# A change to a kernel

A Trainium2 kernel in raw Bass for eight cores. Each change is traced through the code before it is run; then its result is given, and at the end why.

## The inputs

From the reference program:

~~~python
D_MODEL = 1024
BATCH = 4
SEQ = 4096
DEPTH = 1
HEAD_DIM = 64
HEADS_PER_GROUP = D_MODEL // 128
ATT_GROUPS = ((128, 1), (512, 4), (2048, 16))
N_ATT_GROUPS = len(ATT_GROUPS)
N_ATT_HEADS = N_ATT_GROUPS * HEADS_PER_GROUP
ATT_WIDTH = N_ATT_HEADS * HEAD_DIM
ATT_OUT_WIDTH = HEADS_PER_GROUP * HEAD_DIM
ROT_DIM = HEAD_DIM // 4
ROPE_THETA = 500000.0
Q_BLOCK = 128
POOL_WINDOWS = (2, 4, 8, 16)
POOL_GROUPS = len(POOL_WINDOWS)
POOL_GROUP_WIDTH = D_MODEL // 8
POOL_WIDTH = POOL_GROUPS * POOL_GROUP_WIDTH
IN_WIDTH = 3 * ATT_WIDTH + POOL_WIDTH + 2 * D_MODEL
D_FF = -(-8 * D_MODEL // (3 * 256)) * 256
NORM_EPS = 1e-6
kernel_name = "hybrid_dilated_attn_pool_gated_block"
def setup_inputs(seed: int = 0) -> dict:
    key = jax.random.key(seed)
    ks = jax.random.split(key, 16)
    f32 = jnp.float32
    def dense(k, shape, fan_in):
        return jax.random.normal(k, shape, f32) * (fan_in ** -0.5)
    def gain(k, shape):
        return jnp.ones(shape, f32) + 0.02 * jax.random.normal(k, shape, f32)
    return {
        "x": jax.random.normal(ks[0], (BATCH, SEQ, D_MODEL), f32),
        "norm_mix": gain(ks[1], (DEPTH, D_MODEL)),
        "w_in": dense(ks[2], (DEPTH, D_MODEL, IN_WIDTH), D_MODEL),
        "w_pool_group": dense(ks[3], (DEPTH, POOL_GROUPS, POOL_GROUP_WIDTH, POOL_GROUP_WIDTH), POOL_GROUP_WIDTH),
        "pool_scale": gain(ks[4], (DEPTH, POOL_WIDTH)),
        "w_att_branch": dense(ks[5], (DEPTH, ATT_OUT_WIDTH, D_MODEL), ATT_OUT_WIDTH),
        "w_pool_branch": dense(ks[6], (DEPTH, POOL_WIDTH, D_MODEL), POOL_WIDTH),
        "w_out": dense(ks[7], (DEPTH, D_MODEL, D_MODEL), D_MODEL),
        "norm_ffn": gain(ks[8], (DEPTH, D_MODEL)),
        "w_ffn_gate": dense(ks[9], (DEPTH, D_MODEL, D_FF), D_MODEL),
        "w_ffn_up": dense(ks[10], (DEPTH, D_MODEL, D_FF), D_MODEL),
        "w_ffn_down": dense(ks[11], (DEPTH, D_FF, D_MODEL), D_FF),
        "norm_final": gain(ks[12], (D_MODEL,)),
    }
~~~

## The kernel

This version passes the check below. Parts that the changes do not touch are left out, as marked.

~~~python
import numpy as np
import concourse.bass as bass
import concourse.mybir as mybir
from concourse.bass_utils import run_bass_kernel_spmd
from contextlib import ExitStack
from dataclasses import dataclass, field
F32 = mybir.dt.float32
BF16 = mybir.dt.bfloat16
ALU = mybir.AluOpType
AF = mybir.ActivationFunctionType
D = 1024
S = 4096
NT = 2048
DFF = 2816
NJ = 22
EPS = 1e-6
GROUPS = ((128, 1), (512, 4), (2048, 16))
NBLK = (17, 20, 32)
BASE = 16512
UT_H, UT_O, ATT = 0, 8192, 16384
CST, MSK, ONE = 20480, 20608, 21120
A0 = 21248
QK_OFF = (A0, A0 + 3744, A0 + 7968)
V_OFF = (A0 + 2112, A0 + 6048, A0 + 11040)
ACC = A0 + 14112
WP = A0 + 18208
PT = A0 + 21280
RP, RPS, RT1, RT2 = A0 + 22816, A0 + 23584, A0 + 24352, A0 + 24736
TABO = A0 + 25120
NTMP = A0 + 28864
WP2 = A0 + 29888
POOLT = (WP2, A0 + 2048, A0 + 1024, A0)
MERGED, HT4, HT5 = A0 + 3744, A0 + 11936, A0 + 18208
SIG, M12, RING = ACC, ACC + 2048, (TABO, TABO + 2208)
WO = (A0 + 3072, A0 + 24352, A0 + 26656, A0 + 28864, A0 + 29376, A0 + 30912, A0 + 31424, MSK)
ACTT, RS2 = 8192, 19456
FT, SQ2 = ACC, A0
WGU = (TABO, A0 + 3744, A0 + 5792)
WD = (A0 + 7840, A0 + 28192)
SIL = A0 + 10656
OST = (A0 + 27168, A0 + 27680, A0 + 2048, A0 + 2560)
LQK = (4224, 4608, 6144)
TOFF = (0, 2112, 4416)
PIECES = ((2048, 512), (2560, 512), (3072, 512), (3584, 512), (1536, 512), (1024, 512), (512, 512), (0, 512))
LAG, TURN = 15, 5
ADDS = dict(
    one=dict(one=1), vones=dict(vones=1),
    sqa=dict(sq_a=1), sqd=dict(sq_d=1), norm=dict(filled=1, root=2, u=8),
    qk=dict(filled=1, out_a=1), va=dict(filled=1, out_a=1), vd=dict(filled=1, out_d=1),
    gather=dict(rin=32, rps=80), turn=dict(rt=3), back=dict(rout=16, rope=32),
    scores=dict(scored=1, exp=1, masked=1), wsum=dict(summed=1), acc=dict(acc=1), div=dict(den=3, att=2),
    zhalo=dict(filled=1, out_a=4), z=dict(filled=1, out_a=1), zedge=dict(zedge=1), poolmm=dict(filled=1, out_a=1),
    pool=dict(pool=0), gate=dict(filled=1), tanh=dict(out_a=1), yp=dict(filled=1, out_d=1),
    light=dict(branched=1, gm=2), branches=dict(branched=2, gm=3),
    ht=dict(htin=64), zw=dict(zw=16),
    out=dict(outd=1, ht=1), sumsq=dict(sq2a=1), addsq=dict(sq2d=1), mean=dict(stat=1), root2=dict(root2=2),
    ft=dict(ft=1), gu=dict(fg=1, fu=1, sil=1, actt=1), down=dict(downd=1, ht=1), sq7=dict(sq7=1),
    mean2=dict(stat=1), fin=dict(fin=1), hg=dict(hg=1), hgmul=dict(hgm=1))
EMPTIED = dict(norm=("root", 1), qk=("out_a", 0), va=("out_a", 0), vd=("out_d", 0), scores=("exp", 0), acc=("acc", 0),
               zhalo=("out_a", 0), z=("out_a", 0), poolmm=("out_a", 0), tanh=("out_a", 0), yp=("out_d", 0),
               light=("gm", 1), yA=("gm", 2), yP=("gm", 1), out=("ht", 0), root2=("root2", 1), down=("ht", 0),
               sil=("sil", 0), actt=("actt", 0))
# ... lines 63 to 78 left out
class Plan:
    def __init__(self):
        self.order, self.count = [], dict.fromkeys((s for a in ADDS.values() for s in a), 0)
# ... lines 82 to 85 left out
        self.n_item, self.since, self.need, self.even = 0, 0, 1, None
# ... lines 87 to 101 left out
    def put(self, kind, banks=(), **kw):
        it = Item(kind, banks=tuple(banks), **kw)
        it.held = tuple(self.stood[b] for b in it.banks if self.stood[b] is not None)
        for sem, k in ADDS.get(kind, {}).items():
            self.count[sem] += k
        it.at = {**self.count, **self.marks}
        for b in it.banks:
            self.stood[b] = (kind, it)
        self.order.append(it)
        return it
    def emptied_by(self, it, kind, by):
        for b in it.banks:
            if self.stood[b] is not None and self.stood[b][1] is it:
                self.stood[b] = (kind, by)
    def take(self):
        b = 8 - self.nbanks + self.nbank % self.nbanks if self.nbanks > 2 else 4 + self.nbank % 2
        self.nbank += 1
        return (b,)
    def tile(self, u, typ, m, part="own", src=None):
        return lambda: self.put("qk", self.take(), u=u, c=typ, m=m, part=part, src=self.source(src))
    def vtile(self, u, blocks, src=None, on_act=False):
        def emit():
            on_dve = u < 2 and not on_act
            it = self.put("vd" if on_dve else "va", self.take(), u=u, ref=blocks, src=self.source(src))
            self.marks["v_d" if on_dve else "v_a", u] = self.count["out_d" if on_dve else "out_a"]
            return it
        return emit
    def side_by_side(self, items):
        for item in items:
            self.run(item)
        items = self.order[-len(items):]
        for it in items:
            it.side = items
    def source(self, src):
        return self.normed[src] if isinstance(src, int) else src
    def halo(self, u, m=0, src=None):
        return self.tile(u, 1, m, "halo", src)
    def unit_items(self, u):
        items = [self.tile(u, typ, m) for typ in range(2) for m in range(4)]
        items += [self.halo(u, m) for m in range(4 if u % 3 == 2 else 1)]
        blocks = v_blocks(u % 3)
        return items + [self.vtile(u, blocks[b:b + 4]) for b in range(0, len(blocks), 4)], len(items)
    def pair_mode(self, on):
        self.nbanks, self.nbank = 2 if on else 4, 0
    def finish_due(self):
        if self.due and self.norm_q:
            self.put_div()
        self.due = False
    def put_div(self):
        sp, c = self.norm_q.pop(0)
        self.put("div", u=sp, c=c)
    def scores(self, u, s, k=0):
        it = self.put("scores", (0, 1) if k == 0 else (6, 7), u=u, m=s, k=k, c=self.nstep % 3)
        self.nstep += 1
        self.pend.append(it)
    def weighted(self):
        sc = self.pend.pop(0)
        s = sc.m
        self.put("wsum", () if s % 2 else (2, 3), u=sc.u, m=s, ref=sc)
        if s % 2:
            acc = self.put("acc", u=sc.u, m=s // 2)
            self.stood[2] = self.stood[3] = ("acc", acc)
            if sc.u % 3 == 2 and s == 7:
                self.norm_q += [(sc.u // 3, c) for c in range(4)]
    def do_step(self):
        self.finish_due()
        if self.nbanks == 2:
            while self.pend:
                self.weighted()
            for k in range(2):
                self.scores(*self.steps.pop(0), k)
            self.since, self.need = 0, 3
        else:
            if len(self.pend) > 1:
                self.weighted()
            u, s = self.steps.pop(0)
            self.scores(u, s)
            self.since, self.need = 0, 1 + s % 2 if self.even is None else self.even
        self.due = True
    def turn(self):
        _, u, j = self.turns.pop(0)
        self.put("turn", u=u, m=j)
        if j == 3:
            self.put("back", u=u)
    def finish_turns(self):
        while self.turns:
            self.turn()
    def run(self, item, u_done=None):
        it = item()
        self.n_item += 1
        if u_done is not None:
            self.to_gather.append(u_done)
        if self.to_gather and not self.turns:
            v = self.to_gather.pop(0)
            self.put("gather", u=v)
            self.turns += [(self.n_item + TURN + (j if v else 0), v, j) for j in range(4)]
            self.ready[v] = self.n_item + (LAG if v else 14)
        while self.turns and self.turns[0][0] <= self.n_item:
            self.turn()
        self.since += 1
        if self.since == 2:
            self.finish_due()
        if self.since >= self.need and self.steps:
            r = self.ready[self.steps[0][0]]
            if r is not None and r <= self.n_item:
                if self.steps[0] == (0, 0):
                    self.pair_mode(True)
                self.do_step()
        return it
    def retire(self, u):
        while self.steps and self.steps[0][0] <= u:
            self.do_step()
        while self.pend and self.pend[0].u <= u:
            self.weighted()
    def squares(self, i, c0=0, c1=8, half=-1):
        out = []
        for c in range(c0, c1):
            on_dve = c % 2 if half >= 0 else False
            out.append(self.put("sqd" if on_dve else "sqa", m=i, c=c, k=half))
        return out
    def norm(self, i, sq, half=-1):
        self.normed[i] = self.put("norm", self.take(), m=i, k=half, ref=sq, after=self.normed[i - 2] if i > 1 else None)
        if i == 5:
            self.marks["u5"] = self.count["u"]
        return self.normed[i]
    def front(self):
# ... lines 228 to 238 left out
        def half_items(h, src):
            return [self.tile(0, typ, h, "half", src) for typ in range(2)] + [self.vtile(0, b0[2 * h:2 * h + 2], src)]
        def of(u, m):
            return [self.tile(u, 0, m, src=m), self.tile(u, 1, m, src=m),
                    self.vtile(u, b0[4 * m:4 * m + 4] if u == 0 else b1[m:16:4], m, u == 0)]
        def squares(i):
            sq[i] = self.squares(i)
        def norm(i):
            self.norm(i, sq[i])
            if i < 4:
                for k in range(2):
                    self.put("x", m=i + 3, k=k)
# ... lines 251 to 281 left out
        self.put("tab", u=1)
        self.run(a[2])
        self.run(a[5])
        norm(4)
        squares(5)
        self.side_by_side(b[0:2] + b[3:5])
        self.run(self.halo(0, 0, 4), 0)
        for k in range(2):
            self.put("x", m=7, k=k)
        self.run(b[2])
        self.run(b[5])
        norm(5)
        self.run(self.vtile(0, b0[16:17], 4, True))
        squares(6)
        self.run(self.halo(1, 0, 4), 1)
        self.run(self.vtile(1, b1[16:20], 4, True))
        self.pair_mode(False)
        far = [self.tile(2, typ, m) for typ in range(2) for m in range(4)]
        far += [self.halo(2, m, 7 - m) for m in (3, 2)]
        far += [self.vtile(2, b2[k:k + 4]) for k in range(0, 16, 4)]
        far += [self.halo(2, m, 7 - m) for m in (1, 0)]
# ... lines 303 to 322 left out
            if u + 3 < 12:
                self.put("wp", u=u + 3)
            if u == 9:
                for gz in range(3):
                    self.put("zw", c=gz)
            if u == 10:
                self.put("zw", c=3)
                self.put("wpg")
    def pooled(self, z):
        while any(p.m == z.m for p in self.b1_pend):
            self.pool_mm()
        k = z.c + 2 + (2 if z.m == 0 else 0)
        self.count["pool"] += k
        p = self.put("pool", c=z.c, m=z.m, n=k, ref=z, after=self.pre_at.get(z.m))
        self.b1_pend.append(p)
        self.pooled_at[z.c, z.m] = p
    def pool_mm(self):
        p = self.b1_pend.pop(0)
        self.pre_at[p.m] = self.put("poolmm", self.take(), c=p.c, m=p.m, ref=p)
        self.marks["poolt"] = self.count["out_a"]
    def z_item(self, gz, tg):
        def emit():
            if len(self.b1_pend) > 2:
                self.pool_mm()
            it = self.put("z", self.take(), c=gz, m=tg, after=self.edge_at.get(gz))
            if tg < 3:
                self.edge_at[gz] = self.put("zedge", c=gz, m=tg, ref=it)
            self.late.append(it)
            return it
        return emit
    def tanh(self, g):
        self.tanh_at[g.m, g.k] = self.put("tanh", m=g.m, k=g.k, ref=g)
        self.emptied_by(g, "tanh", self.tanh_at[g.m, g.k])
    def gate_item(self, n, held=None):
        def emit():
            g = self.put("gate", self.take(), m=n // 2, k=n % 2)
            if held is None:
                self.tanh(g)
            else:
                held.append(g)
            return g
        return emit
    def yp_item(self, it, bank=None):
        def emit():
            self.yp_at[it] = self.put("yp", (bank,) if bank else self.take(), m=it)
        return emit
    def merge_front(self):
        self.retire(8)
        items, nqk = self.unit_items(11)
        for item in items[8:12] + items[16:20]:
            self.run(item)
        self.finish_turns()
        self.pair_mode(False)
        self.put("zhalo", self.take())
        self.late, self.b1_pend, self.pooled_at, self.pre_at = [], [], {}, {}
        late = self.late
        self.put("gates", c=0)
        self.put("ab", c=0)
        self.put("pb", c=0)
        own, vown = items[0:8], items[12:16]
        for item in own[0:4]:
            self.run(item)
        self.retire(9)
        z = [self.z_item(gz, tg) for gz in (3, 2, 1, 0) for tg in range(4)]
        self.later = []
        g = self.g = [self.gate_item(n, self.later if 8 <= n < 12 else None) for n in range(16)]
        mix = [x_ for k in range(4) for x_ in (own[4 + k], z[k])] + [x_ for k in range(4) for x_ in (vown[k], z[4 + k])]
        mix += [x_ for k in range(4) for x_ in (g[k], z[8 + k])] + [x_ for k in range(3) for x_ in (z[12 + k], g[4 + k])]
        mix += [z[15]]
        self.even = 3
        for k, item in enumerate(mix):
            prev = late.pop(0) if late else None
            done = self.run(item, 11 if item is own[7] else None)
            if item is vown[3]:
                self.wp_last = done
            if prev:
                self.pooled(prev)
            if k == 18:
                self.finish_turns()
                self.put("gates", c=1)
                self.put("ab", c=1)
                self.put("pb", c=1)
            if self.steps and self.steps[0][0] == 11:
                self.even = 0
        left = [g[7]]
        while late:
            self.run(left.pop(0))
            self.pooled(late.pop(0))
        while self.b1_pend or self.steps:
            if self.steps:
                self.do_step()
            if self.b1_pend:
                self.pool_mm()
            if left:
                left.pop(0)()
        self.put("gates", c=2)
        while self.pend:
            self.weighted()
        for it in range(4):
            self.yp_item(it)()
        self.put("pb", c=2)
    def gates(self, it):
        s = it % 2
        gs = [self.put("gate", (4 * s + k,), m=it, k=k) for k in range(2)]
        for g in gs:
            self.tanh(g)
    def branches(self, it):
        s = it % 2
        b = self.branch_at[it] = self.put("branches", (4 * s + 2, 4 * s + 3), m=it)
        self.stood[4 * s + 2], self.stood[4 * s + 3] = ("yA", b), ("yP", b)
# ... lines 433 to 438 left out
        for it in range(32):
# ... lines 440 to 475 left out
    def sumsq(self, c, m, n, k, end=7):
        self.put("sumsq", c=c, m=m, n=n, k=k, ref=self.ht_at[c, m], after=self.sqf_at[c % 2] if c else None)
        if c:
            add = self.sqf_at[c % 2] = self.put("addsq", c=c, m=m, n=n, k=k, part="end" if c == end else "",
                                                after=self.sqo_at[k])
            if c == end:
                self.summed_at = add
# ... lines 483 to 486 left out
        for tg in range(4):
# ... lines 488 to 504 left out
    def mean(self, k, bank):
        self.stat_at = self.sqo_at[k] = self.put("mean", (bank,), k=k, src=self.summed_at)
    def root2(self, k):
        m = self.stat[k] if self.stat else self.stat_at
        self.root_at[k] = self.put("root2", k=k, ref=m, after=self.ft_at[k])
        self.emptied_by(m, "root2", self.root_at[k])
    def put_ft(self, m, c):
        self.ft_at[m % 2] = self.put("ft", m=m, c=c, ref=self.root_at[m % 2])
    stat = None
    def norm_parts(self, tg0):
        self.stat = [None, None]
        def squares(tg, c):
            for x_ in (c, c + 1):
                self.sumsq(x_, tg0 + tg, 512, tg)
        def sums(tg):
            self.mean(tg, 4 + tg)
            self.stat[tg] = self.stat_at
        return [x_ for tg in range(2) for x_ in [lambda tg=tg, c=c: squares(tg, c) for c in range(0, 8, 2)]
                + [lambda tg=tg: sums(tg)]]
# ... lines 524 to 556 left out
        for tg in range(2):
# ... lines 558 to 561 left out
        def fin():
            dc, t0, n, r = fin_q.pop(0)
            self.fin_at[r.k] = self.put("fin", c=dc, m=t0, n=n, ref=r, k=fk[0])
            fk[0] += 1
        def roots(pi, t0, n):
            m = self.sqo_at[0] = self.put("mean2", (pi % 2,), k=pi, n=n, src=self.summed_at)
            r = self.put("root2", k=pi % 2, n=n, ref=m, src=self.fin_at[pi % 2])
            self.emptied_by(m, "root2", r)
            if pi < 3:
                fin_q.extend((dc, t0, n, r) for dc in range(8))
            return r
# ... lines 573 to 594 left out
    def __init__(self, eng):
        self.eng, self.met = eng, {}
    def wait_ge(self, sem, value):
        if value > self.met.get(id(sem), 0):
            self.met[id(sem)] = value
            self.eng.wait_ge(sem, value)
def held_value(held):
    kind, it = held
    sem, early = EMPTIED[kind]
    return sem, it.at[sem] - early
class Memory:
    def __init__(self, nc, es):
        self.nc, self.es, self.nview = nc, es, 0
        def dram(name, shape, dt=F32, kind="ExternalInput"):
            return nc.dram_tensor(name, list(shape), dt, kind=kind).ap()
# ... lines 610 to 615 left out
        ps_s = es.enter_context(nc.psum_tensor("ps_s", [128, 1024], F32))
        ps_o = es.enter_context(nc.psum_tensor("ps_o", [128, 1024], F32))
        ps_p = es.enter_context(nc.psum_tensor("ps_p", [128, 2048], F32))
# ... lines 619 to 632 left out
        self.vs = [bf("v", V_OFF[g], NBLK[g] * 192).rearrange("p (b k) -> p b k", k=192) for g in range(3)]
        self.acc2 = f32("acc", ACC, 4096).rearrange("p (e t) -> p e t", e=2)
        self.pts = [bf("pt", PT + 512 * i, 1024) for i in range(3)]
        self.rp, self.rps, self.rt1, self.rt2 = bf("rp", RP, 1536), bf("rps", RPS, 1536), f32("rt", RT1, 384), f32("rt", RT2, 384)
        self.ntm = [f32("ntm", NTMP + 512 * i, 512) for i in range(2)]
        self.zw = [bf("zw", WP + 512 * gz, 1024).rearrange("p (c n) -> p c n", c=8) for gz in range(4)]
        self.wpgv = bf("wpgs", WP + 2048, 512)
        self.zbuf = [[f32("zbuf", (2 * i + k) * 528, 528) for k in range(2)] for i in range(4)]
        self.tab2 = [f32("ta", 4224 + 528 * i, 528) for i in range(2)]
        self.t16 = f32("t16", 5280, 16)
        self.pre = [bf("pre", 5296 + i * 256, 512) for i in range(4)]
        self.poolt = [bf("poolt", o, 2048) for o in POOLT]
        self.merged = bf("merged", MERGED, 8 * 2048).rearrange("p (c t) -> p c t", c=8)
        self.gate_w = [[bf(("ga", "gp")[k], o + 512 * k, 1024).rearrange("p (c n) -> p c n", c=8) for k in range(2)] for o in RING]
        self.branch_w = [[bf(("ab", "pb")[k], o + 1024 + 256 * k, 512).rearrange("p (c n) -> p c n", c=4) for k in range(2)] for o in RING]
        self.sig = [[f32("sig", SIG + (2 * i + k) * 512, 512) for k in range(2)] for i in range(2)]
        self.m12 = [[f32("m12", M12 + (2 * i + k) * 512, 512) for k in range(2)] for i in range(2)]
        self.sigl = [[f32("sigl", o + 512 * k, 512) for k in range(2)]
                     for o in (6320, 3168, 2112, 1056, 0, 4224, MERGED + 2048, MERGED + 3072)]
# ... lines 652 to 668 left out
    def f32(self, name, off, n):
        return self._at(name, off, n, F32)
    def bf(self, name, off, n):
        return self._at(name, off, n, BF16)
    def _at(self, name, off, n, dt):
        self.nview += 1
        return self.nc.alloc_sbuf_tensor_at(f"{name}_{self.nview}", [128, n], dt, offset=BASE + 4 * off)[:, :]
    def semaphores(self, names):
        for n in names:
            self.sem[n] = self.es.enter_context(self.nc.semaphore(n))
    def u_of(self, i, half=-1):
        t0, n = PIECES[i]
        if half >= 0:
            t0, n = t0 + 256 * half, 256
        return self.uth[:, :, t0:t0 + n] if t0 < 2048 else self.uto[:, :, t0 - 2048:t0 - 2048 + n]
    def x_of(self, i, half=-1):
        return self.piece[i] if half < 0 else self.half[half]
DMA_SEMS = ["cst"] + [f"x{i}" for i in range(8)] + [f"x{i}b" for i in range(8)] + ["msk", "wpg", "rin", "rps", "rout", "rope", "zw", "htin"] + \
# ... lines 687 to 689 left out
def x_landed(i, c=0, half=-1):
    if i == 0:
        return "x0b" if half == 1 else "x0"
    return f"x{i}b" if c >= 4 else f"x{i}"
def tile_of(w, o, c, n):
    return w[:, o:o + c * n].rearrange("p (c n) -> p c n", c=c)
def v_blocks(g):
    d = GROUPS[g][1]
    own = [(b, "own", b // (16 // d) + 128 * d * (b % (16 // d))) for b in range(16)]
    return own + [(16 + r, "halo", 2048 - 128 * d + r) for r in range(d)]
def step_blocks(g, s):
    if g == 1:
        r, q0 = s // 2, 2 * (s % 2)
        return [(4 * r + q, 4 * r + q - 1 if q else 16 + r) for q in (q0, q0 + 1)]
    if g == 0:
        return [(b, b - 1 if b else 16) for b in (2 * s, 2 * s + 1)]
    return [(b, 16 + b) for b in (2 * s, 2 * s + 1)]
def mask_of(mskv, g, s):
    o = 0 if g == 2 else (256 if (s == 0 or (g == 1 and s % 2 == 0)) else 512)
    return mskv[:, o:o + 512].unsqueeze(1).broadcast_to([128, 2, 512])
def own_dst(ap, d, m):
    if d == 1:
        return ap[:, 512 * m:512 * m + 512]
    w = 512 // d
    return ap.rearrange("p (r i) -> p r i", r=d)[:, :, w * m:w * m + w]
def by_residue(ap, d):
    return ap if d == 1 else ap.rearrange("p (i r) -> p r i", r=d)
def chunk_view(ap, g, m):
    if g == 0:
        return ap[:, :, 512 * m:512 * m + 512]
    if g == 1:
        return ap[:, :, m:2048:4]
    return ap.rearrange("p e (i r) -> p e r i", r=16)[:, :, 4 * m:4 * m + 4, :]
def chunk_cont(ap, g):
    return ap.rearrange("p (e r i) -> p e r i", e=2, r=4) if g == 2 else ap.rearrange("p (e t) -> p e t", e=2)
def qk_source(it):
    d = GROUPS[it.u % 3][1]
    if it.part == "half":
        return 128 * it.c, "own", 256 * it.m, 256
    if it.part == "own":
        return 128 * it.c, "own", 512 * it.m, 512
    if d == 16:
        return 128, "halo", 512 * it.m, 512
    return 128, "halo", 2048 - 128 * d, 128 * d
def qk_dest(qk, it):
    d = GROUPS[it.u % 3][1]
    if it.part == "half":
        return qk[:, 2048 * it.c + 256 * it.m:2048 * it.c + 256 * it.m + 256]
    if it.part == "own":
        return own_dst(qk[:, 2048 * it.c:2048 * it.c + 2048], d, it.m)
    if d == 16:
        return own_dst(qk[:, 4096:6144], d, it.m)
    return qk[:, 4096:4096 + 128 * d] if d == 1 else qk[:, 4096:4096 + 128 * d].rearrange("p (r i) -> p r i", r=d)
def turn_cols(it):
    g = it.u % 3
    h = LQK[g] // 16
    return h, slice(it.m * h, it.m * h + h), TOFF[g] + it.m * h, TOFF[g] + LQK[g] // 4 + it.m * h
def tensor_program(pe, plan, M):
    S, need = M.sem, Needs(pe)
    tokens = dict(own=M.uto, halo=M.uth)
    def bank_of(it, k=0):
        return M.bank[it.banks[k]]
    def free(it):
        for held in it.held:
            sem, value = held_value(held)
            need.wait_ge(S[sem], value)
    for it in plan.order:
        kind = it.kind
# ... lines 758 to 768 left out
        elif it.side is not None:
# ... lines 770 to 774 left out
            for c in range(8):
                need.wait_ge(S["u"], it.src.at["u"] - 7 + c)
                for one in it.side:
                    wcol, side, col, n = qk_source(one)
# ... lines 779 to 782 left out
        elif kind == "qk":
# ... lines 784 to 787 left out
            for c in range(8):
                if it.src is not None:
                    need.wait_ge(S["u"], it.src.at["u"] - 7 + c)
                mm = pe.matmul(bank_of(it)[:, 0:n], lhsT=w[:, c, wcol:wcol + 128], rhs=tokens[side][:, c, col:col + n],
                               start=c == 0, stop=c == 7)
            mm.then_inc(S["filled"], 1)
        elif kind in ("va", "vd"):
# ... lines 795 to 797 left out
            for i, (b, side, t0) in enumerate(it.ref):
                for c in range(8):
                    if it.src is not None:
                        need.wait_ge(S["u"], it.src.at["u"] - 7 + c)
                    mm = pe.matmul(bank_of(it)[:, i * 128:(i + 1) * 128], lhsT=tokens[side][:, c, t0:t0 + 127 * d + 1:d],
                                   rhs=w[:, c, 256:384], start=c == 0, stop=c == 7)
# ... lines 804 to 816 left out
        elif kind == "wsum":
            g, sc = it.u % 3, it.ref
            pt, v = M.pts[sc.c], M.vs[g]
            need.wait_ge(S["masked"], sc.at["masked"])
            need.wait_ge(S["out_a"], it.at.get(("v_a", it.u), 0))
            need.wait_ge(S["out_d"], it.at.get(("v_d", it.u), 0))
            need.wait_ge(S["vones"], g + 1)
            free(it)
# ... lines 825 to 842 left out
            free(it)
            for c in range(8):
                mm = pe.matmul(bank_of(it), lhsT=M.zw[it.c][:, c, :], rhs=M.uto[:, c, it.m * 512:it.m * 512 + 512],
                               start=c == 0, stop=c == 7)
            mm.then_inc(S["filled"], 1)
        elif kind == "poolmm":
            need.wait_ge(S["pool"], it.ref.at["pool"])
            need.wait_ge(S["wpg"], 16)
            free(it)
            mm = pe.matmul(bank_of(it), lhsT=M.wpgv[:, it.c * 128:it.c * 128 + 128], rhs=M.pre[it.m], start=True, stop=True)
            mm.then_inc(S["filled"], 1)
        elif kind == "gate":
            dc, tg = divmod(it.m, 4)
            need.wait_ge(S[f"gg{dc % 2}"], 32 * (dc // 2 + 1))
            free(it)
            for c in range(8):
                mm = pe.matmul(bank_of(it), lhsT=M.gate_w[dc % 2][it.k][:, c, :], rhs=M.uto[:, c, tg * 512:tg * 512 + 512],
                               start=c == 0, stop=c == 7)
            mm.then_inc(S["filled"], 1)
        elif kind == "yp":
            dc, tg = divmod(it.m, 4)
            need.wait_ge(S[f"pb{dc % 2}"], 16 * (dc // 2 + 1))
            need.wait_ge(S["out_a"], it.at["poolt"])
            free(it)
            for c in range(4):
# ... lines 868 to 903 left out
        elif kind == "mean":
            need.wait_ge(S["sq2d"], it.src.at["sq2d"])
            free(it)
            pe.matmul(bank_of(it), lhsT=M.onev, rhs=M.sqo[it.k], start=True, stop=True).then_inc(S["stat"], 1)
        elif kind == "gu":
            jb, jj = divmod(it.c, 2)
# ... lines 910 to 947 left out
        elif kind == "mean2":
            n = it.n
            need.wait_ge(S["sq2d"], it.src.at["sq2d"])
            free(it)
            pe.matmul(bank_of(it)[:, 0:n], lhsT=M.onev, rhs=M.sqo[0][:, 0:n], start=True, stop=False)
            need.wait_ge(S["sq7"], it.k + 1)
            pe.matmul(bank_of(it)[:, 0:n], lhsT=M.onev, rhs=M.sqo[1][:, 0:n], start=False, stop=True).then_inc(S["stat"], 1)
def ffn_slot(pp, jb):
    n = jb - 2 if pp == 0 else 9 + jb
    return n % 3, n // 3 + 1
def ffn_passed(pp, jb):
    n = (jb - 2 if pp == 0 else 9 + jb) - 3
    return 4 * (n + 3) if n < 9 else 44 + 4 * (n - 8)
def scalar_program(act, plan, M):
    S, need = M.sem, Needs(act)
    eps = M.cstv[:, 96:97]
    den_of = [(64, 128), (0, 64)]
    for it in plan.order:
        kind = it.kind
# ... lines 967 to 1038 left out
        elif kind == "tanh" and it.m < 8:
            need.wait_ge(S["filled"], it.ref.at["filled"])
            if 1 <= it.m < 5:
                need.wait_ge(S["pool"], plan.pooled_at[4 - it.m, 3].at["pool"])
            elif it.m == 5:
                need.wait_ge(S["pool"], it.at["pool"])
            elif it.m > 5:
                need.wait_ge(S["summed"], 8 * 11)
            act.activation(out=M.sigl[it.m][it.k], in_=M.bank[it.ref.banks[0]], func=AF.Tanh, scale=0.5).then_inc(S["out_a"], 1)
        elif kind == "tanh":
            need.wait_ge(S["filled"], it.ref.at["filled"])
            need.wait_ge(S["att"], 32)
            if it.m >= 10:
                need.wait_ge(S["gm"], plan.branch_at[it.m - 2].at["gm"] - 1)
            act.activation(out=M.sig[it.m % 2][it.k], in_=M.bank[it.ref.banks[0]], func=AF.Tanh, scale=0.5).then_inc(S["out_a"], 1)
        elif kind == "sumsq":
            in_ = M.ht[it.c][:, sumsq_cols(it)]
# ... lines 1056 to 1060 left out
            else:
                if it.after is not None:
                    need.wait_ge(S["sq2d"], it.after.at["sq2d"])
                act.activation(out=M.sqf[it.c % 2][:, 0:it.n], in_=in_, func=AF.Square).then_inc(S["sq2a"], 1)
        elif kind == "root2":
# ... lines 1066 to 1068 left out
            if it.after is not None:
                need.wait_ge(S["ft"], it.after.at["ft"])
            if it.src is not None:
                need.wait_ge(S["fin"], it.src.at["fin"])
            act.activation(out=r, in_=M.bank[it.ref.banks[0]][:, 0:n], func=AF.Ln, scale=1.0, bias=eps).then_inc(S["root2"], 1)
            need.wait_ge(S["root2"], it.at["root2"] - 1)
# ... lines 1075 to 1089 left out
def sumsq_cols(it):
    return slice(it.m, it.m + it.n) if it.m >= 1024 else slice(512 * it.m, 512 * it.m + 512)
def v_views(M, it):
    nb, b0 = len(it.ref), it.ref[0][0]
    by = it.ref[1][0] - b0 if nb > 1 else 1
    out = M.vs[it.u % 3][:, b0:b0 + by * (nb - 1) + 1:by, :].rearrange("p b (h k) -> p b h k", k=64)[:, :, 0:3:2, :]
    return out, M.bank[it.banks[0]][:, 0:nb * 128].rearrange("p (b h k) -> p b h k", b=nb, h=2)
def vector_program(dve, plan, M):
    S, need = M.sem, Needs(dve)
    for it in plan.order:
        kind = it.kind
# ... lines 1101 to 1119 left out
        elif kind == "vd":
            need.wait_ge(S["filled"], it.at["filled"])
            out, in_ = v_views(M, it)
            dve.tensor_copy(out=out, in_=in_).then_inc(S["out_d"], 1)
        elif kind == "turn":
            h, cols, cs, sn = turn_cols(it)
# ... lines 1126 to 1131 left out
            need.wait_ge(S["rt"], rt + 2)
            dve.tensor_tensor(out=M.rp[:, cols], in0=M.rt1[:, 0:h], in1=M.rt2[:, 0:h], op=ALU.add).then_inc(S["rt"], 1)
        elif kind == "scores":
            both = M.pts[it.c].rearrange("p (e k) -> p e k", e=2)
# ... lines 1136 to 1138 left out
        elif kind == "acc":
# ... lines 1140 to 1148 left out
            else:
                need.wait_ge(S["acc"], it.at["acc"] - 1)
                dve.tensor_tensor(out=av, in0=po, in1=av, op=ALU.add).then_inc(S["acc"], 1)
        elif kind == "div":
            cols = slice(512 * it.c, 512 * it.c + 512)
# ... lines 1154 to 1156 left out
                dve.tensor_tensor(out=M.att[pr, it.u, cols], in0=M.acc2[pr, e, cols], in1=M.ntm[it.c % 2][pr, :],
                                  op=ALU.mult).then_inc(S["att"], 1)
        elif kind == "pool":
            gz, tg, z = it.c, it.m, M.zbuf[it.c][it.m % 2]
            cur, lo, sh, done = z, 0, 1, it.at["pool"] - it.n
            need.wait_ge(S["out_a"], it.ref.at["out_a"])
            if tg:
                need.wait_ge(S["zedge"], it.ref.after.at["zedge"])
            need.wait_ge(S["pool"], done)
            for lvl in range(gz + 1):
                nxt, nlo = M.tab2[lvl % 2], lo + sh
                need.wait_ge(S["pool"], done)
                dve.tensor_tensor(out=nxt[:, nlo:528], in0=cur[:, nlo:528], in1=cur[:, nlo - sh:528 - sh],
                                  op=ALU.add).then_inc(S["pool"], 1)
                cur, lo, sh, done = nxt, nlo, 2 * sh, done + 1
            need.wait_ge(S["pool"], done)
            if it.after is not None:
                need.wait_ge(S["filled"], it.after.at["filled"])
            dve.scalar_tensor_tensor(out=M.pre[tg], in0=cur[:, 16:528], scalar=1.0 / 2 ** (gz + 1), in1=z[:, 16:528],
                                     op0=ALU.mult, op1=ALU.subtract).then_inc(S["pool"], 1)
            if tg == 0:
                need.wait_ge(S["pool"], done + 1)
                dve.tensor_tensor(out=M.t16, in0=cur[:, 16:32], in1=M.cstv[:, 28 + gz * 16:44 + gz * 16],
                                  op=ALU.mult).then_inc(S["pool"], 1)
                need.wait_ge(S["pool"], done + 2)
                dve.tensor_tensor(out=M.pre[0][:, 0:16], in0=M.t16, in1=z[:, 16:32], op=ALU.subtract).then_inc(S["pool"], 1)
        elif kind == "yp":
            need.wait_ge(S["filled"], it.at["filled"])
            need.wait_ge(S["out_a"], plan.tanh_at[it.m, 1].at["out_a"])
            dve.scalar_tensor_tensor(out=M.sigl[it.m][1], in0=M.sigl[it.m][1], scalar=1.0, in1=M.bank[it.banks[0]], op0=ALU.add,
                                     op1=ALU.mult).then_inc(S["out_d"], 1)
        elif kind == "light":
            dc, tg = divmod(it.m, 4)
            need.wait_ge(S["branched"], it.at["branched"])
            need.wait_ge(S["out_a"], plan.tanh_at[it.m, 0].at["out_a"])
            dve.scalar_tensor_tensor(out=M.sigl[it.m][0], in0=M.sigl[it.m][0], scalar=1.0, in1=M.bank[it.banks[0]], op0=ALU.add,
                                     op1=ALU.mult).then_inc(S["gm"], 1)
            need.wait_ge(S["gm"], it.at["gm"] - 1)
            need.wait_ge(S["out_d"], plan.yp_at[it.m].at["out_d"])
            dve.tensor_tensor(out=M.merged[:, dc, tg * 512:tg * 512 + 512], in0=M.sigl[it.m][0], in1=M.sigl[it.m][1],
                              op=ALU.add).then_inc(S["gm"], 1)
        elif kind == "branches":
            dc, tg = divmod(it.m, 4)
            s, gm = it.m % 2, it.at["gm"]
            need.wait_ge(S["branched"], it.at["branched"] - 1)
            need.wait_ge(S["out_a"], plan.tanh_at[it.m, 0].at["out_a"])
            if it.m >= 10:
                need.wait_ge(S["gm"], plan.branch_at[it.m - 2].at["gm"])
            dve.scalar_tensor_tensor(out=M.m12[s][0], in0=M.sig[s][0], scalar=1.0, in1=M.bank[it.banks[0]], op0=ALU.add,
                                     op1=ALU.mult).then_inc(S["gm"], 1)
            need.wait_ge(S["branched"], it.at["branched"])
            need.wait_ge(S["out_a"], plan.tanh_at[it.m, 1].at["out_a"])
            dve.scalar_tensor_tensor(out=M.m12[s][1], in0=M.sig[s][1], scalar=1.0, in1=M.bank[it.banks[1]], op0=ALU.add,
                                     op1=ALU.mult).then_inc(S["gm"], 1)
            need.wait_ge(S["gm"], gm - 1)
            dve.tensor_tensor(out=M.merged[:, dc, tg * 512:tg * 512 + 512], in0=M.m12[s][0], in1=M.m12[s][1],
                              op=ALU.add).then_inc(S["gm"], 1)
        elif kind == "out":
            h = M.ht[it.c][:, it.m * 512:it.m * 512 + 512]
            need.wait_ge(S["outd"], it.at["outd"])
            need.wait_ge(S["htin"], 512)
            dve.scalar_tensor_tensor(out=h, in0=M.bank[it.banks[0]], scalar=0.5, in1=h, op0=ALU.mult,
                                     op1=ALU.add).then_inc(S["ht"], 1)
        elif kind == "addsq":
            need.wait_ge(S["sq2a"], it.at["sq2a"])
            if it.c > 1:
                need.wait_ge(S["sq2d"], it.at["sq2d"] - 1)
            if it.part == "end":
                if it.after is not None:
                    need.wait_ge(S["stat"], it.after.at["stat"])
                out = M.sqo[it.k][:, 0:it.n]
            else:
                out = M.sqa[:, 0:it.n]
            dve.tensor_tensor(out=out, in0=M.sqa[:, 0:it.n], in1=M.sqf[it.c % 2][:, 0:it.n], op=ALU.add).then_inc(S["sq2d"], 1)
        elif kind == "ft":
            need.wait_ge(S["root2"], it.ref.at["root2"])
# ... lines 1233 to 1241 left out
        elif kind == "down":
            t0 = it.k if it.part else (2 * it.u + it.m) * 512
            h = M.ht[it.c][:, t0:t0 + it.n]
            need.wait_ge(S["downd"], it.at["downd"])
            dve.tensor_tensor(out=h, in0=M.bank[it.banks[0]][:, 0:it.n], in1=h, op=ALU.add).then_inc(S["ht"], 1)
        elif kind == "fin":
            k = it.k % 10
# ... lines 1249 to 1259 left out
def gpsimd_program(pool, plan, M):
    S, need = M.sem, Needs(pool)
    for it in plan.order:
        kind = it.kind
# ... lines 1264 to 1284 left out
            g = it.u % 3
            n = LQK[g]
            s = M.rout[it.u % 2, 0:32 * n]
            rows = s.rearrange("(q x) -> q x", x=n)
            need.wait_ge(S["rt"], it.at["rt"])
            pool.dma_start(out=s.rearrange("(p x) -> p x", x=n // 4), in_=M.rp[:, 0:n // 4]).then_inc(S["rout"], 16)
            need.wait_ge(S["rout"], 16 * (it.u + 1))
            for e in range(2):
                pool.dma_start(out=M.qk[g][64 * e:64 * e + 16, :], in_=rows[16 * e:16 * e + 16, :]).then_inc(S["rope"], 16)
        elif kind == "zw":
            need.wait_ge(S["filled"], it.at["filled"])
            pool.dma_start(out=M.zw[it.c], in_=tile_of(M.w_in, 36864 + 1024 * it.c, 8, 128)).then_inc(S["zw"], 16)
        elif kind == "wpg":
            pool.dma_start(out=M.wpgv, in_=M.wpg).then_inc(S["wpg"], 16)
        elif kind == "gates":
            dc = it.c
            if dc == 0:
                need.wait_ge(S["rt"], it.at["rt"])
            elif dc == 1:
# ... lines 1304 to 1343 left out
def sync_program(sp, plan, M):
    S, need = M.sem, Needs(sp)
    sp.dma_start(out=M.cstv, in_=M.cst).then_inc(S["cst"], 16)
    for it in plan.order:
        kind = it.kind
# ... lines 1349 to 1357 left out
        elif kind == "gather":
# ... lines 1359 to 1361 left out
            rows, fine = s.rearrange("(q x) -> q x", x=n), s.rearrange("(p x) -> p x", x=n // 4)
            need.wait_ge(S["out_a"], it.at["out_a"])
            for e in range(2):
                sp.dma_start(out=rows[16 * e:16 * e + 16, :], in_=M.qk[g][64 * e:64 * e + 16, :]).then_inc(S["rin"], 16)
# ... lines 1366 to 1396 left out
def build_program():
    nc = bass.Bass("TRN2", target_bir_lowering=False)
    plan = Plan()
    with ExitStack() as es:
        M = Memory(nc, es)
        M.semaphores(dict.fromkeys([*plan.count, *DMA_SEMS]))
        with nc.Block() as block:
            @block.tensor
            def _(pe):
                tensor_program(pe, plan, M)
            @block.scalar
            def _(act):
                scalar_program(act, plan, M)
            @block.vector
            def _(dve):
                vector_program(dve, plan, M)
            @block.gpsimd
            def _(pool):
                gpsimd_program(pool, plan, M)
            @block.sync
            def _(sp):
                sync_program(sp, plan, M)
    return nc
_NC_CACHE = {}
# ... lines 1421 to 1455 left out
    def tiled(w, cols, n):
        k = w.shape[0] // 128
        t = w[:, cols].reshape(k, 128, len(cols) // n, n).transpose(1, 2, 0, 3)
        return np.ascontiguousarray(t.reshape(128, -1))
# ... lines 1460 to 1487 left out
        for gz in range(4):
# ... lines 1489 to 1509 left out
~~~

## The check

Each version is built for the chip and then run in the instruction-level simulator with its race detector on. The run must end, and the outputs must be finite and agree with the reference within bounds. A version can fail by a data race, a semaphore race, a deadlock, NaN or inf, wrong values, a read of memory that it has not written, or a refusal by the build. The simulator fills memory that was never written with NaN and refuses most reads of bytes that still belong to an earlier tile.

## Change 1, to the kernel above

~~~diff
--- before.py
+++ after.py
@@ -50,7 +50,7 @@
     gather=dict(rin=32, rps=80), turn=dict(rt=3), back=dict(rout=16, rope=32),
     scores=dict(scored=1, exp=1, masked=1), wsum=dict(summed=1), acc=dict(acc=1), div=dict(den=3, att=2),
     zhalo=dict(filled=1, out_a=4), z=dict(filled=1, out_a=1), zedge=dict(zedge=1), poolmm=dict(filled=1, out_a=1),
-    pool=dict(pool=0), gate=dict(filled=1), tanh=dict(out_a=1), yp=dict(filled=1, out_d=1),
+    pool=dict(pool=0), sums=dict(sums=0), gate=dict(filled=1), tanh=dict(out_a=1), yp=dict(filled=1, out_d=1),
     light=dict(branched=1, gm=2), branches=dict(branched=2, gm=3),
     ht=dict(htin=64), zw=dict(zw=16),
     out=dict(outd=1, ht=1), sumsq=dict(sq2a=1), addsq=dict(sq2d=1), mean=dict(stat=1), root2=dict(root2=2),
@@ -288,9 +288,9 @@
         self.run(self.halo(0, 0, 4), 0)
         for k in range(2):
             self.put("x", m=7, k=k)
+        norm(5)
         self.run(b[2])
         self.run(b[5])
-        norm(5)
         self.run(self.vtile(0, b0[16:17], 4, True))
         squares(6)
         self.run(self.halo(1, 0, 4), 1)
@@ -331,11 +331,23 @@
     def pooled(self, z):
         while any(p.m == z.m for p in self.b1_pend):
             self.pool_mm()
-        k = z.c + 2 + (2 if z.m == 0 else 0)
+        if z.c == 2 or z.c == 1 and z.m < 3:
+            self.finish_sums()
+            self.count["sums"] += z.c + 1
+            self.summing.append(self.put("sums", c=z.c, m=z.m, n=z.c + 1, ref=z, src=self.pooled_at.get(self.sums_of)))
+            self.sums_of = z.c, z.m
+        else:
+            self.pool_item(z, z.c + 2 + (2 if z.m == 0 else 0))
+            self.finish_sums()
+    def pool_item(self, z, k, sums=None):
         self.count["pool"] += k
-        p = self.put("pool", c=z.c, m=z.m, n=k, ref=z, after=self.pre_at.get(z.m))
+        p = self.put("pool", c=z.c, m=z.m, n=k, ref=z, src=sums, after=self.pre_at.get(z.m))
         self.b1_pend.append(p)
         self.pooled_at[z.c, z.m] = p
+    def finish_sums(self):
+        while self.summing:
+            it = self.summing.pop(0)
+            self.pool_item(it.ref, 3 if it.m == 0 else 1, it)
     def pool_mm(self):
         p = self.b1_pend.pop(0)
         self.pre_at[p.m] = self.put("poolmm", self.take(), c=p.c, m=p.m, ref=p)
@@ -375,6 +387,7 @@
         self.pair_mode(False)
         self.put("zhalo", self.take())
         self.late, self.b1_pend, self.pooled_at, self.pre_at = [], [], {}, {}
+        self.summing, self.sums_of = [], None
         late = self.late
         self.put("gates", c=0)
         self.put("ab", c=0)
@@ -383,11 +396,11 @@
         for item in own[0:4]:
             self.run(item)
         self.retire(9)
-        z = [self.z_item(gz, tg) for gz in (3, 2, 1, 0) for tg in range(4)]
+        z = [self.z_item(gz - k, tg) for gz in (3, 1) for tg in range(4) for k in range(2)]
         self.later = []
         g = self.g = [self.gate_item(n, self.later if 8 <= n < 12 else None) for n in range(16)]
         mix = [x_ for k in range(4) for x_ in (own[4 + k], z[k])] + [x_ for k in range(4) for x_ in (vown[k], z[4 + k])]
-        mix += [x_ for k in range(4) for x_ in (g[k], z[8 + k])] + [x_ for k in range(3) for x_ in (z[12 + k], g[4 + k])]
+        mix += [x_ for k in range(4) for x_ in (g[k], z[8 + k])] + [g[4], z[12], g[5]] + z[13:15]
         mix += [z[15]]
         self.even = 3
         for k, item in enumerate(mix):
@@ -404,10 +417,11 @@
                 self.put("pb", c=1)
             if self.steps and self.steps[0][0] == 11:
                 self.even = 0
-        left = [g[7]]
+        left = [g[6], g[7]]
         while late:
             self.run(left.pop(0))
             self.pooled(late.pop(0))
+        self.finish_sums()
         while self.b1_pend or self.steps:
             if self.steps:
                 self.do_step()
@@ -639,6 +653,7 @@
         self.wpgv = bf("wpgs", WP + 2048, 512)
         self.zbuf = [[f32("zbuf", (2 * i + k) * 528, 528) for k in range(2)] for i in range(4)]
         self.tab2 = [f32("ta", 4224 + 528 * i, 528) for i in range(2)]
+        self.tabg = [f32("tg", o, 528) for o in (7344, WP + 2304)]
         self.t16 = f32("t16", 5280, 16)
         self.pre = [bf("pre", 5296 + i * 256, 512) for i in range(4)]
         self.poolt = [bf("poolt", o, 2048) for o in POOLT]
@@ -1163,7 +1178,10 @@
             if tg:
                 need.wait_ge(S["zedge"], it.ref.after.at["zedge"])
             need.wait_ge(S["pool"], done)
-            for lvl in range(gz + 1):
+            if it.src is not None:
+                need.wait_ge(S["sums"], it.src.at["sums"])
+                cur = M.tabg[gz % 2]
+            for lvl in range(gz + 1 if it.src is None else 0):
                 nxt, nlo = M.tab2[lvl % 2], lo + sh
                 need.wait_ge(S["pool"], done)
                 dve.tensor_tensor(out=nxt[:, nlo:528], in0=cur[:, nlo:528], in1=cur[:, nlo - sh:528 - sh],
@@ -1291,6 +1309,20 @@
             need.wait_ge(S["rout"], 16 * (it.u + 1))
             for e in range(2):
                 pool.dma_start(out=M.qk[g][64 * e:64 * e + 16, :], in_=rows[16 * e:16 * e + 16, :]).then_inc(S["rope"], 16)
+        elif kind == "sums":
+            cur, lo, sh, done = M.zbuf[it.c][it.m % 2], 0, 1, it.at["sums"] - it.n
+            need.wait_ge(S["out_a"], it.ref.at["out_a"])
+            if it.m:
+                need.wait_ge(S["zedge"], it.ref.after.at["zedge"])
+            if it.src is not None:
+                need.wait_ge(S["pool"], it.src.at["pool"])
+            for lvl in range(it.c + 1):
+                nxt, nlo = M.tabg[lvl % 2], lo + sh
+                if done:
+                    need.wait_ge(S["sums"], done)
+                pool.tensor_tensor(out=nxt[:, nlo:528], in0=cur[:, nlo:528], in1=cur[:, nlo - sh:528 - sh],
+                                   op=ALU.add).then_inc(S["sums"], 1)
+                cur, lo, sh, done = nxt, nlo, 2 * sh, done + 1
         elif kind == "zw":
             need.wait_ge(S["filled"], it.at["filled"])
             pool.dma_start(out=M.zw[it.c], in_=tile_of(M.w_in, 36864 + 1024 * it.c, 8, 128)).then_inc(S["zw"], 16)
~~~

### Trace

**Step 1. The hunks, in order.**
- ADDS: adds a kind `sums` with semaphore `sums`; its count is added by hand in the plan.
- front: `norm(5)` moves ahead of `self.run(b[2])` and `self.run(b[5])`; it touches the `take()` rotation, piece 5 of `u` and the mark `u5`.
- pooled / pool_item / finish_sums: items with c=2, or c=1 and m<3, become a `sums` item now and a `pool` item later; touches `b1_pend`, `pre_at`, `pooled_at` and the `pool` counts.
- merge_front: initialises `summing` and `sums_of`; z order becomes pairs (3,tg),(2,tg), then (1,tg),(0,tg); the tail of `mix` and `left` change; a closing `finish_sums()` is added.
- Memory: `tabg` at 7344 and WP+2304, 528 words of F32 each.
- vector_program: with `it.src`, the level loop is skipped and `cur = M.tabg[gz % 2]`.
- gpsimd_program: a `sums` branch with `tensor_tensor` adds from `zbuf` to `tabg`.

**Step 2. norm(5).** Does the move break a count? `norm` adds filled=1, root=2, u=8, and each consumer takes its value from `it.at` in the new order. `squares(5)` was put before the side-by-side group, and `after=self.normed[3]` is the same item. `marks["u5"]` is `count["u"]` right after norm 5, and no other printed kind adds `u`. The bank comes from `take()`, and `it.held` is formed from `self.stood`, so the bank order follows the move. The norm lines in the engine programs are left out; the printed plan shows nothing broken here.

**Step 3. tabg space.** Does `tabg[0]`, 7344 to 7872, overlap a neighbour? `zbuf` ends at 4224, `tab2` at 5280, `t16` at 5296, `pre` at 6320, and `sigl[0]` takes 6320 to 7344. It lies within `uth` (0 to 8192). The last printed `uth` readers (unit 11 halos, `zhalo`) precede every z on PE, and the first sums waits `need.wait_ge(S["out_a"], it.ref.at["out_a"])`, an ACT evacuation that follows them. `tabg[1]`, WP+2304 to WP+2832, starts where `wpgv` ends (2048 + 256 words). Later tenants lie in `HT5`, whose load waits are left out. The area is clear of the other buffers in use at this time.

**Step 4. The Pool adds.** Both operands and the output are SBUF F32 and start at partition 0, so no PSUM is touched. For sums (2,0), n=3: done=0, level 0 writes tabg[0], wait 1, level 1 writes tabg[1], wait 2, level 2 writes tabg[0]. The Vector side reads `M.tabg[2 % 2]`, which is tabg[0]: right. For c=1, n=2 and the last is tabg[1], which is `tabg[1 % 2]`: right. The Trainium skill warns under GPSIMD that consecutive Pool instructions do not order the cores; each level after the first carries a `sums` wait. Reuse of tabg by the next sums waits `it.src.at["pool"]`, the previous delayed pool item. This place closes on those two waits.

**Step 5. Counts of pool.** A delayed item has `k` = 3 at m=0 and 1 otherwise. In vector_program, done = at − n; the loop runs zero times; one `scalar_tensor_tensor` gives one increment; at tg==0 two more follow. Totals 3 and 1 agree.

**Step 6. The plan by hand, first half.** The z list is z0=(3,0), z1=(2,0), z2=(3,1), z3=(2,1), ..., z6=(3,3), z7=(2,3), z8=(1,0), z9=(0,0), z10=(1,1), z11=(0,1), ...
- pooled z0: pool(3,0); pend [30].
- pooled z1: the guard emits poolmm 30; sums(2,0).
- pooled z2: pool(3,1), then `finish_sums` puts pool(2,0) with after = poolmm 30; pend [31,20].
- pooled z3: the guard emits poolmm 31; sums(2,1).
- pooled z4: pool 32, pool 21; pend [20,32,21]; z5 emission emits poolmm 20, since the length is above 2.
- pooled z5: poolmm 32, sums(2,2). z6: pool 33, pool 22; z7 emission emits poolmm 21. pooled z7: poolmm 33, sums(2,3); pend [22].

Here the delayed item (2,m) is finished after (3,m+1), a different m, so it shares no `pre` slot with the item put just before it. Each `pre[m]` rewrite waits for the poolmm that read the previous value. This half is ordered.

**Step 7. Second half.** Does the same hold for the pair (1,tg),(0,tg)?
- k=18, pooled z8=(1,0): no pending m=0; `finish_sums` puts pool(2,3), pend [22,23]; sums(1,0) is put.
- k=20, pooled z9=(0,0): the guard `while any(p.m == z.m for p in self.b1_pend)` finds no m=0. The else branch puts pool(0,0) with after=`pre_at[0]`=poolmm 20; pend [22,23,00]. Then `self.finish_sums()` calls `pool_item` for (1,0), which has no guard: pool(1,0) is put, also with after=`pre_at[0]`=poolmm 20. pend [22,23,00,10].

Both pool items write `out=M.pre[tg]` with tg=0. poolmm 00 has not been put yet, so `pre_at[0]` cannot name it.

**Step 8. Does any wait hold pool(1,0) back?** On the Vector engine, pool(0,0) writes `pre[0]`. Then pool(1,0) waits `out_a` of z8, `pool` at its done, `sums` of (1,0), and `filled` for poolmm 20. None of these follows poolmm 00. On PE, poolmm 00 waits `S["pool"] >= it.ref.at["pool"]`, the end of pool(0,0), then reads `rhs=M.pre[it.m]`, which is `pre[0]`. So the PE read and the Vector write of pool(1,0) have no order between them in either direction. PE must first pass z10, with poolmm 22 ahead of it, and later poolmms, so the overwrite probably comes first, and poolmm 00 would then multiply group 0's weights by group 1's data.

**Step 9. Middle and last trips.** z10=(1,1): sums; z11=(0,1): pool(0,1) then pool(1,1), both on `pre[1]`: the same fault. z12, z13 repeat it on `pre[2]`. z14=(1,3) has m=3 and takes the direct branch; at z15=(0,3) the guard emits poolmm 13 first, so only this pair is ordered. Three of four pairs are exposed.

**Step 10. Does something stop earlier?** A cycle would need an engine to wait on a later item. sums(1,0) waits pool(2,3), put just before it; that waits sums(2,3) and poolmm 33, both earlier. tanh m=3 (g6) waits pool(1,3), put at k=29, before g6. tanh m=2 waits pool(2,3), put at k=18, before g4. No cycle shows. `sums` is incremented by Pool alone and each later add waits for the previous value, so no semaphore race shows. The waits in left-out lines (z on ACT, gates, zedge) are not guessed at.

**Step 11. Weighing.** The fault met first is the unordered write of `pre[0]` by pool(1,0) against the poolmm(0,0) read, present on every schedule. Wrong pool-branch values would be its consequence, but the race detector is expected to report the conflicting accesses before outputs are compared. The forecast is a data race.

Verdict before the run: it fails with a data race (chance of passing: 3 in 100).

### Result

The version failed with a data race.

~~~text
RaceCondition: Single-core race (core 0)
READ(pre_52_94) without proper synchronization with prior op WRITE(pre_52_94) which is DVE instruction #442, but this READ is only synchronized with DVE instructions through #441.
Prior Instruction I-12262 : DVE TensorScalarPtr out=[dt.bfloat16@pre_52_94_set:[[512, 128], [1, 512]]] in=[dt.float32@tg_48_90_set+16:[[528, 128], [1, 512]], 0.25, dt.float32@zbuf_39_81_set+16:[[528, 128], [1, 512]]] op0=AluOpType.mult reverse0=False op1=AluOpType.subtract reverse1=False apply_transpose=False is_tensor_scalar_addr=False is_scalar_tensor_tensor=True is_tensor_tensor_scan=False negate_second_output=False  update:S[pool]++1
Current Instruction I-5837 :  PE Matmult out=[dt.float32@ps_p_set:[[2048, 128], [1, 512]]] in=[dt.bfloat16@pre_52_94_set:[[512, 128], [1, 512]], dt.bfloat16@wpgs_36_78_set:[[512, 128], [1, 128]]] start_tensor_calc=True stop_tensor_calc=True tile_size=(128, 128) tile_position=(0, 0)  update:S[filled]++1
~~~

## Trying a fix

Steps 7 to 9 found it: by view order `pre_52` is `pre[2]`, `0.25` and `tg_48` mark DVE #442 as pool(1,2), and PE's read, ordered only through #441, is poolmm(0,2). `finish_sums` must drain same-`m` poolmms before `pool_item`, so `pre_at` names the reader; this covers all three pairs.

~~~diff
--- before.py
+++ after.py
@@ -348,4 +348,6 @@
         while self.summing:
             it = self.summing.pop(0)
+            while any(p.m == it.m for p in self.b1_pend):
+                self.pool_mm()
             self.pool_item(it.ref, 3 if it.m == 0 else 1, it)
     def pool_mm(self):
~~~

Each delayed pool(1,m) now follows poolmm(0,m) in the plan, waits for its `filled` count, and the matmul reads before the overwrite. In the first half the added loop finds nothing to emit. The new risk is that poolmms come earlier and shift the bank rotation; their waits still name earlier items. A hidden fault in left-out readers of the new layout, or late reuse of `tabg`, stays possible, but a pass is more likely. Chance of passing: 82 in 100.

The patched version passed the check.

The run confirms that draining the same-`m` `poolmm` items before `pool_item` clears the race and gives right values in the simulator; the patched version was not run on a chip. The patch cures the fault. Vector starts every write of a delayed pool(1,m) to `pre[m]` only after poolmm(0,m), an order that the shared buffer needs, and older pending poolmms are drained with it. The move of `norm(5)` was not tested alone.

## Why change 1 failed

The rule comes from the code: a buffer may be rewritten only after a wait that orders the write after the matmul that reads it. In the kernel before the change, the guard `while any(p.m == z.m for p in self.b1_pend)` ran before every pool item, so `pre_at` always named the last reader of that `pre` buffer.

A chip would be harmed without the repair: its engines run independently, and group 0's weights could meet group 1's data.

The trace in hindsight. Step 7 decided it: two pool items on one `pre` slot, the second unguarded.

Step 11 is false in "The fault met first is the unordered write of `pre[0]`": the message names `pre[2]`, though poolmm(0,0) comes earlier on PE. Step 8 is then likely false in "have no order between them in either direction". For `pre[0]` and `pre[1]`, scores put after pool(1,m) likely reach a `wsum`, which waits `masked`, before the poolmm. PE is then ordered after the overwrite, giving wrong values rather than a race (not run). poolmm(0,2) likely comes too soon for that. Step 9's "the same fault" therefore holds for the overwrite, likely not for the missing order.

The pass of the patched version settles steps 3 to 5 for the simulator only.

To carry over. When a change delays an item that writes a reused buffer, check that the drain of that buffer's pending reader runs where the write is put, not only where the item was first considered. Then check whether other waits order the reader after the overwrite, which turns a race into wrong values.
